# A change to a kernel

A Trainium2 kernel in Tile. Each change is traced through the code before it is run; then its result is given, and at the end why.

## The inputs

From the reference program:

~~~python
D_MODEL = 1024
BATCH = 1
SEQ = 512
DEPTH = 1
CHUNK = 64
POOL_WINDOWS = (2, 4, 8, 16)
N_POOL_GROUPS = len(POOL_WINDOWS)
POOL_WIDTH = D_MODEL // 2
POOL_GROUP_DIM = POOL_WIDTH // N_POOL_GROUPS
SSM_HEAD_DIM = 64
SSM_WIDTH = 3 * D_MODEL // 2
SSM_HEADS = SSM_WIDTH // SSM_HEAD_DIM
SSM_GROUPS = 4
SSM_STATE = 128
CONV_WIDTH = 4
MIX_WIDTH = POOL_WIDTH + SSM_WIDTH
CONV_CHANNELS = SSM_WIDTH + 2 * SSM_GROUPS * SSM_STATE
IN_PROJ_WIDTH = POOL_WIDTH + SSM_WIDTH + CONV_CHANNELS + SSM_HEADS
D_FF = 2816
FFN_RES_WEIGHT = 0.5
N_SUBLAYERS = 3
NORM_EPS = 1e-5
kernel_name = "hybrid_pool_ssd_macaron_adaln_block"
_first_inputs = setup_inputs
~~~

The reference program's inputs, by name, type and shape:

~~~text
x: float32 [1, 512, 1024]
c: float32 [1, 1024]
w_ada: float32 [1, 1024, 9216]
b_ada: float32 [1, 9216]
norm_g: float32 [1, 3, 1024]
ffn1_in: float32 [1, 1024, 5632]
ffn1_out: float32 [1, 2816, 1024]
w_in: float32 [1, 1024, 4632]
w_pool: float32 [1, 4, 128, 128]
pool_scale: float32 [1, 512]
conv_w: float32 [1, 4, 2560]
conv_b: float32 [1, 2560]
dt_bias: float32 [1, 24]
a_log: float32 [1, 24]
d_skip: float32 [1, 24]
ssm_norm_g: float32 [1, 1536]
w_out: float32 [1, 2048, 1024]
ffn2_in: float32 [1, 1024, 5632]
ffn2_out: float32 [1, 2816, 1024]
final_g: float32 [1024]
~~~

## The kernel

This version passes the check below.

~~~python
from contextlib import ExitStack
import numpy as np
import concourse.bass as bass
import concourse.tile as tile
from concourse import mybir
F32 = mybir.dt.float32
F32R = mybir.dt.float32r
I32 = mybir.dt.int32
AF = mybir.ActivationFunctionType
ALU = mybir.AluOpType
PSUM = bass.MemoryType.PSUM
P = 128
NT = 512
HT = 256
KD = 8
NPAIR = 22
PORTIONS = ((0, 8), (8, 16), (16, 22))
NHEAD = 24
NG = 4
NCHK = 4
EPS = 1e-5
NSTART = 3
RING = 6
RAW = 3
NBIG = 44
NTMP = 8
FULL = (0, NT)
HALVES = ((0, HT), (HT, NT))
C_C = 0
C_BADA = 8
C_NG = C_BADA + 72
C_FG = C_NG + 24
C_CW = C_FG + 8
C_CB = C_CW + 80
C_PS = C_CB + 20
C_SG = C_PS + 4
C_DS = C_SG + 12
C_DTB = C_DS + 12
C_AL = C_DTB + NHEAD
NVEC = C_AL + NHEAD
K_ID = 0
K_TRI = 128
K_MASK = 256
K_CNT = 768
K_SEL = 784
NCONST = K_SEL + NHEAD
class Weights:
    def __init__(self, nc, pool, units):
        self.nc, self.pool, self.units = nc, pool, units
        self.tiles = []
        self.used = 0
    def ensure(self, upto):
        nc = self.nc
        while len(self.tiles) < min(upto, len(self.units)):
            _, ap, n = self.units[len(self.tiles)]
            raw = self.pool.tile([P, 1024], F32, name="w_raw", tag="w_raw", bufs=RAW)
            lo = self.pool.tile([P, 1024], F32R, name="w_lo", tag="w_lo", bufs=RING)
            hi = self.pool.tile([P, 1024], F32R, name="w_hi", tag="w_hi", bufs=RING)
            nc.sync.dma_start(out=raw[:, :n], in_=ap)
            nc.scalar.copy(out=hi[:, :n], in_=raw[:, :n])
            nc.vector.tensor_tensor(out=lo[:, :n], in0=raw[:, :n], in1=hi[:, :n].bitcast(F32), op=ALU.subtract)
            self.tiles.append((hi, lo))
    def take(self, keys, ahead=RING):
        i = self.used
        self.ensure(max(i + len(keys), i + ahead))
        for j, key in enumerate(keys):
            assert self.units[i + j][0] == key, (self.units[i + j][0], key)
        self.used = i + len(keys)
        out = self.tiles[i:i + len(keys)]
        for j in range(i, i + len(keys)):
            self.tiles[j] = None
        return out
class Block:
    def __init__(self, ctx, tc, a):
        self.tc, self.nc, self.a = tc, tc.nc, a
        self.sb = ctx.enter_context(tc.tile_pool(name="sb", bufs=1))
        self.ps = ctx.enter_context(tc.tile_pool(name="ps", bufs=1, space=PSUM))
        self.W = Weights(self.nc, self.sb, self.plan())
        self.pending = None
    def big(self, dt=F32):
        return self.sb.tile([P, NT], dt, name="big", tag="big", bufs=NBIG)
    def tmp(self, dt=F32):
        return self.sb.tile([P, NT], dt, name="tmp", tag="tmp", bufs=NTMP)
    def bank(self, tag="mm"):
        return self.ps.tile([P, NT], F32, name="ps_" + tag, tag=tag, bufs={"mm": 4, "t": 2, "y": 2}[tag])
    def plan(self):
        a = self.a
        u = [(("s", k), a["w1s"][k], NSTART * 256) for k in range(KD)]
        def ffn(f, first):
            for pi, (p0, p1) in enumerate(PORTIONS):
                for j in range(max(p0, first), p1):
                    for ab in range(2):
                        u.append((("in", f, j, ab), a["ffn%d_in" % f][2 * j + ab], 1024))
                for m in range(KD):
                    u.append((("out", f, pi, m), a["ffn%d_out" % f][m, :, p0 * P:p1 * P], (p1 - p0) * P))
        def mix(t):
            u.append((("mix", t), a["w_in"][t], 1024))
        ffn(1, NSTART)
        for t in range(4):
            mix(t)
        u.append((("dt",), a["w_dt"], KD * NHEAD))
        for step in self.mixer_steps():
            if step[0] in ("conv", "z"):
                for t in self.mix_tiles(*step):
                    mix(t)
            elif step[0] == "out":
                k0, k1 = step[1], step[2]
                for m in range(KD):
                    u.append((("mo", k0, m), a["w_out"][m, :, k0 * P:k1 * P], (k1 - k0) * P))
        ffn(2, 0)
        return u
    @staticmethod
    def mixer_steps():
        return (("conv", 0), ("z", 0), ("ssd", 0), ("conv", 1), ("z", 1), ("out", 0, 7), ("ssd", 1),
                ("conv", 2), ("z", 2), ("ssd", 2), ("conv", 3), ("z", 3), ("ssd", 3), ("out", 7, 13), ("out", 13, 16))
    @staticmethod
    def mix_tiles(kind, g):
        if kind == "z":
            return [4 + 3 * g + i for i in range(3)]
        return [28 + g, 32 + g] + [16 + 3 * g + i for i in range(3)]
    def mm3(self, ps, w, wc, act, sl, first, last, mcols=P):
        hi, lo = w
        ahi, alo = act
        n = sl[1] - sl[0]
        s = slice(*sl)
        c = slice(wc * mcols, (wc + 1) * mcols)
        o = ps[0:mcols, 0:n]
        T = self.nc.tensor
        T.matmul(o, lhsT=hi[:, c], rhs=ahi[:, s], start=first, stop=False)
        T.matmul(o, lhsT=hi[:, c], rhs=alo[:, s], start=False, stop=False)
        T.matmul(o, lhsT=lo[:, c], rhs=ahi[:, s], start=False, stop=last)
    def split(self, src, hi, lo, sl=FULL):
        s = slice(*sl)
        n = sl[1] - sl[0]
        self.nc.scalar.copy(out=hi[:, s], in_=src[:, :n])
        self.nc.vector.tensor_tensor(out=lo[:, s], in0=src[:, :n], in1=hi[:, s].bitcast(F32), op=ALU.subtract)
    def rstd(self, acc, sl, count):
        nc, V = self.nc, self.nc.vector
        n = sl[1] - sl[0]
        ps = self.bank("t")
        nc.tensor.matmul(ps[:, :n], lhsT=self.ones, rhs=acc[:, sl[0]:sl[1]], start=True, stop=True)
        v, y, t, u = (self.tmp()[:, :n] for _ in range(4))
        V.tensor_scalar(out=v, in0=ps[:, :n], scalar1=1.0 / count, scalar2=EPS, op0=ALU.mult, op1=ALU.add)
        V.tensor_scalar(out=y.bitcast(I32), in0=v.bitcast(I32), scalar1=-0.5, scalar2=float(0x5F3759DF),
                        op0=ALU.mult, op1=ALU.add)
        V.tensor_tensor(out=t, in0=y, in1=y, op=ALU.mult)
        V.tensor_tensor(out=t, in0=t, in1=v, op=ALU.mult)
        V.tensor_scalar(out=u, in0=t, scalar1=0.375, scalar2=-1.25, op0=ALU.mult, op1=ALU.add)
        V.tensor_tensor(out=u, in0=u, in1=t, op=ALU.mult)
        V.scalar_tensor_tensor(out=y, in0=u, scalar=1.875, in1=y, op0=ALU.add, op1=ALU.mult)
        V.tensor_tensor(out=t, in0=y, in1=y, op=ALU.mult)
        V.scalar_tensor_tensor(out=t, in0=t, scalar=-0.5, in1=v, op0=ALU.mult, op1=ALU.mult)
        V.scalar_tensor_tensor(out=y, in0=t, scalar=1.5, in1=y, op0=ALU.add, op1=ALU.mult)
        return y
    def square_into(self, src, sl, acc, first):
        s = slice(*sl)
        if first:
            self.nc.scalar.activation(out=acc[:, s], in_=src, func=AF.Square)
            return
        q = self.tmp()[:, :sl[1] - sl[0]]
        self.nc.scalar.activation(out=q, in_=src, func=AF.Square)
        self.nc.vector.tensor_tensor(out=acc[:, s], in0=acc[:, s], in1=q, op=ALU.add)
    def ada_first(self, k):
        nc = self.nc
        pa = self.bank("t")
        for q in range(4):
            w = self.big()
            nc.sync.dma_start(out=w, in_=self.a["ada0"][k, q])
            for r in range(2):
                d = 2 * q + r
                o = 32 * (d % 4)
                nc.tensor.matmul(pa[o:o + 32, 0:HT], lhsT=self.sc32[:, d, :], rhs=w[:, r * HT:(r + 1) * HT],
                                 start=d < 4, stop=d >= 4)
        row = self.tmp()
        nc.scalar.copy(out=row[:, :HT], in_=pa[:, :HT])
        pt = self.bank("t")
        for j in range(2):
            nc.tensor.transpose(out=pt[:, j * P:(j + 1) * P], in_=row[:, j * P:(j + 1) * P], identity=self.ident)
        nc.vector.tensor_reduce(out=self.mod[:, 0:2, k],
                                in_=pt[:, :HT].rearrange("p (j q r) -> p j q r", j=2, r=32)[:, :, :, 0],
                                axis=mybir.AxisListType.X, op=ALU.add)
        nc.vector.tensor_tensor(out=self.mod[:, 0:2, k], in0=self.mod[:, 0:2, k], in1=self.bada[:, 0:2, k], op=ALU.add)
        nc.vector.scalar_tensor_tensor(out=self.gs[:, 0, k:k + 1], in0=self.mod[:, 1, k:k + 1], scalar=1.0,
                                       in1=self.ng[:, 0, k:k + 1], op0=ALU.add, op1=ALU.mult)
    def ada_rest(self):
        nc, V = self.nc, self.nc.vector
        for j in (2, 4, 3, 5, 7, 6, 8):
            row = None
            for h in range(2):
                acc = self.big()
                for q in range(KD):
                    w = self.big()
                    nc.sync.dma_start(out=w, in_=self.a["ada"][j - 2, h, q])
                    s = self.sc[:, q:q + 1]
                    if q == 0:
                        V.tensor_scalar(out=acc, in0=w, scalar1=s, scalar2=None, op0=ALU.mult)
                    else:
                        V.scalar_tensor_tensor(out=acc, in0=w, scalar=s, in1=acc, op0=ALU.mult, op1=ALU.add)
                    if q < KD - 1:
                        yield
                ps = self.bank("t")
                nc.tensor.matmul(ps[0:32, :], lhsT=self.ones[:, 0:32], rhs=acc, start=True, stop=True)
                row = self.tmp()
                nc.scalar.copy(out=row[0:1, :], in_=ps[0:1, :])
                nc.gpsimd.dma_start(out=self.mod[64 * h:64 * (h + 1), j, :],
                                    in_=row[0:1, :].rearrange("o (p k) -> o p k", k=KD))
                if h == 0:
                    yield
            m = self.mod[:, j, :]
            V.tensor_tensor(out=m, in0=m, in1=self.bada[:, j, :], op=ALU.add)
            sub, typ = divmod(j, 3)
            if typ == 1:
                V.scalar_tensor_tensor(out=self.gs[:, sub, :], in0=m, scalar=1.0, in1=self.ng[:, sub, :],
                                       op0=ALU.add, op1=ALU.mult)
            elif typ == 2 and sub != 1:
                V.tensor_scalar(out=m, in0=m, scalar1=0.5, scalar2=None, op0=ALU.mult)
            yield
    def pump(self, n):
        for _ in range(n):
            next(self.bg, None)
    def modulate(self, sub, k, sl, rs, h):
        nc = self.nc
        n = sl[1] - sl[0]
        t = self.tmp()[:, :n]
        nc.vector.tensor_tensor(out=t, in0=self.x[:, k, sl[0]:sl[1]], in1=rs, op=ALU.mult)
        h32 = self.tmp()[:, :n]
        nc.scalar.activation(out=h32, in_=t, func=AF.Identity, scale=self.gs[:, sub, k:k + 1],
                             bias=self.mod[:, 3 * sub, k:k + 1])
        self.split(h32, h[k][0], h[k][1], sl)
    def new_h(self):
        return [(self.big(F32R), self.big(F32R)) for _ in range(KD)]
    def norm_h(self, sub, halves=HALVES):
        h = self.new_h()
        for sl in halves:
            rs = self.rstd(self.sacc, sl, KD * P)
            for k in range(KD):
                self.modulate(sub, k, sl, rs, h)
        return h
    def add_out(self, ps, m, sl, gate, stats):
        n = sl[1] - sl[0]
        xs = self.x[:, m, sl[0]:sl[1]]
        self.nc.vector.scalar_tensor_tensor(out=xs, in0=ps[:, :n], scalar=self.mod[:, gate, m:m + 1], in1=xs,
                                            op0=ALU.mult, op1=ALU.add)
        if stats:
            self.square_into(xs, sl, self.sacc, m == 0)
    def out_proj(self, keys, acts, gate, last, late):
        nk = len(acts)
        full = KD - late if last else KD
        for m in range(full):
            (w,) = self.W.take(keys[m:m + 1])
            ps = self.bank()
            for k in range(nk):
                self.mm3(ps, w, k, acts[k], FULL, k == 0, k == nk - 1)
            self.add_out(ps, m, FULL, gate, last)
            self.pump(1)
        if full == KD:
            return
        ws = self.W.take(keys[full:])
        for sl in HALVES:
            for m in range(full, KD):
                ps = self.bank()
                for k in range(nk):
                    self.mm3(ps, ws[m - full], k, acts[k], sl, k == 0, k == nk - 1)
                self.add_out(ps, m, sl, gate, True)
    def glu(self, pa, pb, sl, g):
        nc = self.nc
        n = sl[1] - sl[0]
        sa = self.tmp()[:, :n]
        nc.scalar.activation(out=sa, in_=pa[:, :n], func=AF.Silu)
        g32 = self.tmp()[:, :n]
        nc.vector.tensor_tensor(out=g32, in0=sa, in1=pb[:, :n], op=ALU.mult)
        self.split(g32, g[0], g[1], sl)
    def new_act(self):
        return self.big(F32R), self.big(F32R)
    def pair(self, f, j, h, g):
        wa, wb = self.W.take([("in", f, j, 0), ("in", f, j, 1)])
        pa, pb = self.bank(), self.bank()
        for ps, w in ((pa, wa), (pb, wb)):
            for k in range(KD):
                self.mm3(ps, w, k, h[k], FULL, k == 0, k == KD - 1)
        self.glu(pa, pb, FULL, g)
    def pairs_by_halves(self, f, js, h, gs):
        ws = self.W.take([("in", f, j, ab) for j in js for ab in range(2)])
        for sl in HALVES:
            pss = [self.bank() for _ in ws]
            for k in range(KD):
                for ps, w in zip(pss, ws):
                    self.mm3(ps, w, k, h[k], sl, k == 0, k == KD - 1)
            for i, g in enumerate(gs):
                self.glu(pss[2 * i], pss[2 * i + 1], sl, g)
    def ffn(self, f, h, gate, first, pumps):
        for pi, (p0, p1) in enumerate(PORTIONS):
            gs = {j: self.new_act() for j in range(p0, p1)} if pi else self.g0
            j = p0 if pi else first
            while j < p1:
                if f == 2 and j == 0:
                    self.pairs_by_halves(f, (0, 1), h, (gs[0], gs[1]))
                    j = 2
                    continue
                self.pair(f, j, h, gs[j])
                self.pump(pumps)
                j += 1
            last = pi == len(PORTIONS) - 1
            self.out_proj([("out", f, pi, m) for m in range(KD)], [gs[j] for j in range(p0, p1)], gate, last, 4)
    def start(self):
        nc, sb, a = self.nc, self.sb, self.a
        V, S = nc.vector, nc.scalar
        vec = sb.tile([P, NVEC], F32, name="vec")
        nc.sync.dma_start(out=vec, in_=a["vec"])
        cst = sb.tile([P, NCONST], F32, name="cst")
        self.x = sb.tile([P, KD, NT], F32, name="x")
        for k in range(KD):
            nc.sync.dma_start(out=self.x[:, k, :], in_=a["x"][:, k, :])
        nc.gpsimd.dma_start(out=cst, in_=a["cst"])
        self.cst = cst
        self.vec = vec
        self.bada = vec[:, C_BADA:C_BADA + 72].rearrange("p (j k) -> p j k", k=KD)
        self.ng = vec[:, C_NG:C_NG + 24].rearrange("p (j k) -> p j k", k=KD)
        self.ident = cst[:, K_ID:K_ID + P]
        self.tri = cst[:, K_TRI:K_TRI + P]
        ones = sb.tile([P, P], F32, name="ones")
        V.memset(ones, 1.0)
        self.ones = ones
        self.sc = sb.tile([P, KD], F32, name="sc")
        S.activation(out=self.sc, in_=vec[:, C_C:C_C + KD], func=AF.Silu)
        self.sc32 = sb.tile([P, KD, 32], F32, name="sc32")
        V.tensor_copy(out=self.sc32, in_=self.sc.broadcast_to([P, KD, 32]))
        self.mod = sb.tile([P, 9, KD], F32, name="mod")
        self.gs = sb.tile([P, 3, KD], F32, name="gs")
        self.sacc = sb.tile([P, NT], F32, name="sacc")
        for k in range(KD):
            self.square_into(self.x[:, k, :], FULL, self.sacc, k == 0)
        rs = self.rstd(self.sacc, FULL, KD * P)
        h = self.new_h()
        pss = [self.bank() for _ in range(4)] + [self.bank("y") for _ in range(2)]
        for k in range(KD):
            self.ada_first(k)
            (w,) = self.W.take([("s", k)], ahead=1)
            self.modulate(0, k, FULL, rs, h)
            for i in range(2 * NSTART):
                self.mm3(pss[i], w, i, h[k], FULL, k == 0, k == KD - 1)
        self.g0 = {j: self.new_act() for j in range(*PORTIONS[0])}
        for j in range(NSTART):
            self.glu(pss[2 * j], pss[2 * j + 1], FULL, self.g0[j])
        self.bg = self.ada_rest()
        return h
    def mix_tile(self, t, h):
        (w,) = self.W.take([("mix", t)])
        ps = self.bank()
        for k in range(KD):
            self.mm3(ps, w, k, h[k], FULL, k == 0, k == KD - 1)
        return ps
    def pool_in(self, h):
        nc = self.nc
        ws = self.W.take([("mix", t) for t in range(4)])
        us = [self.big() for _ in range(4)]
        for sl in HALVES:
            pss = [self.bank() for _ in ws]
            for k in range(KD):
                for ps, w in zip(pss, ws):
                    self.mm3(ps, w, k, h[k], sl, k == 0, k == KD - 1)
            for ps, u in zip(pss, us):
                nc.scalar.copy(out=u[:, sl[0]:sl[1]], in_=ps[:, :HT])
        return us
    def pool_mix(self, us, acts):
        nc, V = self.nc, self.nc.vector
        for i, u in enumerate(us):
            win = 2 << i
            s, step = u, 1
            while step < win:
                d = self.tmp()
                V.tensor_tensor(out=d[:, step:], in0=s[:, step:], in1=s[:, :NT - step], op=ALU.add)
                V.tensor_copy(out=d[:, :step], in_=s[:, :step])
                s, step = d, 2 * step
            d = self.tmp()
            e = win - 1
            V.scalar_tensor_tensor(out=d[:, e:], in0=s[:, e:], scalar=1.0 / win, in1=u[:, e:],
                                   op0=ALU.mult, op1=ALU.subtract)
            V.tensor_tensor(out=d[:, :e], in0=s[:, :e], in1=self.cst[:, K_CNT:K_CNT + e], op=ALU.mult)
            V.tensor_tensor(out=d[:, :e], in0=d[:, :e], in1=u[:, :e], op=ALU.subtract)
            ps = self.bank("t")
            nc.tensor.matmul(ps, lhsT=self.wpool[:, i * P:(i + 1) * P], rhs=d, start=True, stop=True)
            m = self.tmp()
            nc.scalar.activation(out=m, in_=ps, func=AF.Identity, scale=self.vec[:, C_PS + i:C_PS + i + 1])
            self.split(m, *acts[i])
    def dt_all(self, h):
        nc, V, S, T = self.nc, self.nc.vector, self.nc.scalar, self.nc.tensor
        sb = self.sb
        (w,) = self.W.take([("dt",)])
        ps = self.bank()
        for k in range(KD):
            self.mm3(ps, w, k, h[k], FULL, k == 0, k == KD - 1, mcols=NHEAD)
        raw = self.tmp()
        S.copy(out=raw[0:NHEAD, :], in_=ps[0:NHEAD, :])
        pt = self.bank("t")
        NC = NCHK * NHEAD
        for c in range(NCHK):
            T.transpose(out=pt[:, c * NHEAD:(c + 1) * NHEAD], in_=raw[0:NHEAD, c * P:(c + 1) * P],
                        identity=self.ident[0:NHEAD, 0:NHEAD])
        def col(name):
            return sb.tile([P, NCHK, NHEAD], F32, name=name)
        def flat(t):
            return t.rearrange("p c h -> p (c h)")
        def rep(ap):
            return ap.rearrange("p (o h) -> p o h", o=1).broadcast_to([P, NCHK, NHEAD])
        ea = sb.tile([P, NHEAD], F32, name="ea")
        S.activation(out=ea, in_=self.vec[:, C_AL:C_AL + NHEAD], func=AF.Exp)
        xb, e, r, s, s2, p = (col("dt%d" % i) for i in range(6))
        V.tensor_tensor(out=xb, in0=pt[:, :NC].rearrange("p (c h) -> p c h", h=NHEAD),
                        in1=rep(self.vec[:, C_DTB:C_DTB + NHEAD]), op=ALU.add)
        V.scalar_tensor_tensor(out=e, in0=xb, scalar=-1.0, in1=xb, op0=ALU.mult, op1=ALU.min)
        S.activation(out=e, in_=e, func=AF.Exp)
        V.tensor_scalar(out=r, in0=e, scalar1=2.0, scalar2=None, op0=ALU.add)
        V.reciprocal(out=r, in_=r)
        V.tensor_tensor(out=s, in0=e, in1=r, op=ALU.mult)
        V.tensor_tensor(out=s2, in0=s, in1=s, op=ALU.mult)
        V.tensor_scalar(out=p, in0=s2, scalar1=1.0 / 15, scalar2=None, op0=ALU.mult)
        for n in (13, 11, 9, 7, 5, 3):
            V.scalar_tensor_tensor(out=p, in0=p, scalar=1.0 / n, in1=s2, op0=ALU.add, op1=ALU.mult)
        V.scalar_tensor_tensor(out=p, in0=p, scalar=1.0, in1=s, op0=ALU.add, op1=ALU.mult)
        V.tensor_scalar(out=xb, in0=xb, scalar1=0.0, scalar2=None, op0=ALU.max)
        self.dt = col("dt")
        V.scalar_tensor_tensor(out=self.dt, in0=p, scalar=2.0, in1=xb, op0=ALU.mult, op1=ALU.add)
        a2 = sb.tile([P, NCHK, 56], F32, name="a2")
        V.memset(a2, 0.0)
        for o in (0, 32):
            V.scalar_tensor_tensor(out=a2[:, :, o:o + NHEAD], in0=self.dt, scalar=-1.0, in1=rep(ea),
                                   op0=ALU.mult, op1=ALU.mult)
        pc = self.bank("t")
        T.matmul(pc[:, 0:NC], lhsT=self.tri, rhs=a2[:, :, 0:NHEAD], start=True, stop=True)
        pe = self.bank("t")
        T.matmul(pe[:, 0:NC], lhsT=self.ones, rhs=a2[:, :, 0:NHEAD], start=True, stop=True)
        self.ncs = col("ncs")
        S.mul(out=flat(self.ncs), in_=pc[:, 0:NC], mul=-1.0)
        self.dst = col("dst")
        V.tensor_tensor(out=flat(self.dst), in0=pe[:, 0:NC], in1=flat(self.ncs), op=ALU.add)
        S.activation(out=self.dst, in_=self.dst, func=AF.Exp)
        self.dec = col("dec")
        S.activation(out=flat(self.dec), in_=pe[:, 0:NC], func=AF.Exp)
        pr = self.bank("t")
        for c in range(NCHK):
            T.matmul(pr[0:56, c * P:(c + 1) * P], lhsT=a2[:, c, :], rhs=self.tri, start=True, stop=True)
        self.csr = sb.tile([56, NT], F32R, name="csr")
        S.copy(out=self.csr, in_=pr[0:56, :])
        V.tensor_tensor(out=self.csr[32:56, :], in0=pr[32:56, :], in1=self.csr[32:56, :].bitcast(F32),
                        op=ALU.subtract)
        self.sel = sb.tile([56, NHEAD], F32R, name="sel")
        S.copy(out=self.sel, in_=self.cst[0:56, K_SEL:K_SEL + NHEAD])
        self.selp = sb.tile([56, NHEAD, 64], F32R, name="selp")
        V.tensor_copy(out=self.selp, in_=self.cst[0:56, K_SEL:K_SEL + NHEAD].broadcast_to([56, NHEAD, 64]))
        self.maskr = sb.tile([P, NT], F32R, name="maskr")
        S.copy(out=self.maskr, in_=self.cst[:, K_MASK:K_MASK + NT])
        self.idr = sb.tile([P, P], F32R, name="idr")
        S.copy(out=self.idr, in_=self.ident)
    def conv(self, g, h):
        nc, V, S = self.nc, self.nc.vector, self.nc.scalar
        outs = []
        for t in self.mix_tiles("conv", g):
            i = t - 16
            ps = self.mix_tile(t, h)
            acc = self.tmp()
            def tap(j):
                return self.vec[:, C_CW + 4 * i + j:C_CW + 4 * i + j + 1]
            S.activation(out=acc, in_=ps, func=AF.Identity, scale=tap(3), bias=self.vec[:, C_CB + i:C_CB + i + 1])
            for s in range(1, 4):
                V.scalar_tensor_tensor(out=acc[:, s:], in0=ps[:, :NT - s], scalar=tap(3 - s), in1=acc[:, s:],
                                       op0=ALU.mult, op1=ALU.add)
            o = self.big()
            S.activation(out=o, in_=acc, func=AF.Silu)
            outs.append(o)
        return outs
    def ssd(self, g, bc, xss, zs, acts):
        nc, V, S, T = self.nc, self.nc.vector, self.nc.scalar, self.nc.tensor
        bt, ct = bc
        def c_(c):
            return slice(c * P, (c + 1) * P)
        pt = self.bank("t")
        for c in range(NCHK):
            T.transpose(out=pt[:, c_(c)], in_=bt[:, c_(c)], identity=self.ident)
        btok = self.big()
        S.copy(out=btok, in_=pt)
        pt = self.bank("t")
        for c in range(NCHK):
            T.matmul(pt[:, c_(c)], lhsT=bt[:, c_(c)], rhs=ct[:, c_(c)], start=True, stop=True)
        sc = self.big()
        S.copy(out=sc, in_=pt)
        ys = []
        acc = self.big()
        for i in range(3):
            h0 = 6 * g + 2 * i
            xs = xss[i]
            def heads(t, c0=0, c1=NCHK):
                return t[:, c0:c1, h0:h0 + 2].broadcast_to([P, c1 - c0, 2, 64])
            def v4(t):
                return t.rearrange("p (c h d) -> p c h d", h=2, d=64)
            pt = self.bank("t")
            for c in range(NCHK):
                T.transpose(out=pt[:, c_(c)], in_=xs[:, c_(c)], identity=self.ident)
            xd = self.big()
            V.tensor_tensor(out=v4(xd), in0=v4(pt), in1=heads(self.dt), op=ALU.mult)
            xe = self.big()
            V.tensor_tensor(out=v4(xe[:, :3 * P]), in0=v4(xd[:, :3 * P]), in1=heads(self.dst, 0, 3), op=ALU.mult)
            pst = self.bank("t")
            for c in range(3):
                T.matmul(pst[:, c_(c)], lhsT=btok[:, c_(c)], rhs=xe[:, c_(c)], start=True, stop=True)
            st = self.big()
            S.copy(out=st[:, c_(0)], in_=pst[:, c_(0)])
            for c in (1, 2):
                V.tensor_tensor(out=v4(st[:, c_(c)]), in0=v4(st[:, c_(c - 1)]), in1=heads(self.dec, c, c + 1),
                                op=ALU.mult)
                V.tensor_tensor(out=st[:, c_(c)], in0=st[:, c_(c)], in1=pst[:, c_(c)], op=ALU.add)
            yd = self.bank("y")
            for r in range(2):
                hd = h0 + r
                pd = self.bank("t")
                T.matmul(pd, lhsT=self.idr, rhs=self.maskr, start=True, stop=False)
                T.matmul(pd, lhsT=self.sel[:, hd:hd + 1].broadcast_to([56, P]), rhs=self.csr, start=False, stop=True)
                e = self.big()
                for c in range(NCHK):
                    S.activation(out=e[:, c_(c)], in_=pd[:, c_(c)], func=AF.Exp, bias=self.ncs[:, c, hd:hd + 1])
                m = self.big()
                V.tensor_tensor(out=m, in0=e, in1=sc, op=ALU.mult)
                for c in range(NCHK):
                    T.matmul(yd[64 * r:64 * (r + 1), c_(c)], lhsT=xd[:, c * P + 64 * r:c * P + 64 * (r + 1)],
                             rhs=m[:, c_(c)], start=True, stop=True)
            yo = self.bank("y")
            for c in range(3):
                T.matmul(yo[:, c_(c)], lhsT=st[:, c_(c)], rhs=ct[:, c_(c + 1)], start=True, stop=True)
            pe = self.bank("t")
            T.matmul(pe[:, :3 * P], lhsT=self.selp[:, h0:h0 + 2, :], rhs=self.csr[:, P:], start=True, stop=True)
            ec = self.tmp()
            S.activation(out=ec[:, :3 * P], in_=pe[:, :3 * P], func=AF.Exp)
            y = self.big()
            q = 3 * g + i
            V.scalar_tensor_tensor(out=y, in0=xs, scalar=self.vec[:, C_DS + q:C_DS + q + 1], in1=yd,
                                   op0=ALU.mult, op1=ALU.add)
            V.tensor_tensor(out=ec[:, :3 * P], in0=ec[:, :3 * P], in1=yo[:, :3 * P], op=ALU.mult)
            V.tensor_tensor(out=y[:, P:], in0=y[:, P:], in1=ec[:, :3 * P], op=ALU.add)
            V.tensor_tensor(out=y, in0=y, in1=zs[i], op=ALU.mult)
            self.square_into(y, FULL, acc, i == 0)
            ys.append(y)
        rs = self.rstd(acc, FULL, 3 * P)
        for i, y in enumerate(ys):
            q = 3 * g + i
            V.scalar_tensor_tensor(out=y, in0=y, scalar=self.vec[:, C_SG + q:C_SG + q + 1], in1=rs,
                                   op0=ALU.mult, op1=ALU.mult)
            self.split(y, *acts[i])
    def mixer(self, h):
        nc, sb = self.nc, self.sb
        self.wpool = sb.tile([P, NT], F32, name="wpool")
        nc.gpsimd.dma_start(out=self.wpool, in_=self.a["w_pool"])
        us = self.pool_in(h)
        self.dt_all(h)
        acts = {i: self.new_act() for i in range(4)}
        self.pool_mix(us, acts)
        conv, z = {}, {}
        for step in self.mixer_steps():
            kind, g = step[0], step[1]
            if kind == "conv":
                conv[g] = self.conv(g, h)
            elif kind == "z":
                z[g] = []
                for t in self.mix_tiles("z", g):
                    ps = self.mix_tile(t, h)
                    o = self.big()
                    nc.scalar.activation(out=o, in_=ps, func=AF.Silu)
                    z[g].append(o)
                self.pump(2)
            elif kind == "ssd":
                o = [self.new_act() for _ in range(3)]
                for i in range(3):
                    acts[4 + 3 * g + i] = o[i]
                self.ssd(g, conv[g][:2], conv[g][2:], z[g], o)
            else:
                k0, k1 = step[1], step[2]
                last = k1 == 16
                self.out_proj([("mo", k0, m) for m in range(KD)], [acts[k] for k in range(k0, k1)], 5, last, 4)
    def finish(self):
        nc = self.nc
        for sl in HALVES:
            s = slice(*sl)
            rs = self.rstd(self.sacc, sl, KD * P)
            for k in range(KD):
                o = self.x[:, k, s]
                nc.vector.scalar_tensor_tensor(out=o, in0=o, scalar=self.vec[:, C_FG + k:C_FG + k + 1], in1=rs,
                                               op0=ALU.mult, op1=ALU.mult)
                nc.sync.dma_start(out=self.a["out"][:, k, s], in_=o)
    def run(self):
        h = self.start()
        self.ffn(1, h, 2, NSTART, 4)
        self.pump(1000)
        h = self.norm_h(1)
        self.mixer(h)
        h = self.norm_h(2)
        self.g0 = {j: self.new_act() for j in range(*PORTIONS[0])}
        self.ffn(2, h, 8, 0, 0)
        self.finish()
def constants():
    c = np.zeros((P, NCONST), np.float32)
    c[:, K_ID:K_ID + P] = np.eye(P)
    m, l = np.arange(P)[:, None], np.arange(P)[None, :]
    c[:, K_TRI:K_TRI + P] = m <= l
    c[:, K_MASK:K_MASK + NT] = np.tile(np.where(m <= l, 0.0, -1e30), (1, NCHK))
    c[:, K_CNT:K_CNT + 16] = 1.0 / np.arange(1, 17)
    for h in range(NHEAD):
        c[[h, 32 + h], K_SEL + h] = 1.0
    return c
def arrange(inputs):
    v = {n: np.asarray(a) for n, a in inputs.items()}
    a = {}
    a["x"] = v["x"][0].T.reshape(KD, P, NT).transpose(1, 0, 2)
    def cols(t):
        return t.reshape(-1, P).T
    vec = [cols(v["c"][0]), cols(v["b_ada"][0]), cols(v["norm_g"][0].reshape(-1)), cols(v["final_g"]),
           v["conv_w"][0].reshape(4, 20, P).transpose(2, 1, 0).reshape(P, 80), cols(v["conv_b"][0]),
           cols(v["pool_scale"][0]), cols(v["ssm_norm_g"][0]), cols(np.repeat(v["d_skip"][0], 64)),
           np.tile(v["dt_bias"][0], (P, 1)), np.tile(v["a_log"][0], (P, 1))]
    a["vec"] = np.concatenate(vec, axis=1)
    assert a["vec"].shape == (P, NVEC)
    a["cst"] = constants()
    wa = v["w_ada"][0].reshape(KD, P, 9, KD, P)
    a["ada0"] = wa[:, :, 0:2].transpose(3, 1, 0, 2, 4).reshape(KD, P, 4, NT).transpose(0, 2, 1, 3)
    a["ada"] = wa[:, :, 2:].transpose(2, 0, 1, 4, 3).reshape(7, KD, P, 2, NT).transpose(0, 3, 1, 2, 4)
    def w_in(t):
        t = t[0].reshape(KD, P, 2, NPAIR, P)
        return t.transpose(3, 2, 1, 0, 4).reshape(2 * NPAIR, P, KD * P)
    def w_out(t):
        return t[0].reshape(-1, P, KD, P).transpose(2, 1, 0, 3).reshape(KD, P, -1)
    a["ffn1_in"] = w_in(v["ffn1_in"])
    a["w1s"] = a["ffn1_in"][:2 * NSTART].reshape(2 * NSTART, P, KD, P).transpose(2, 1, 0, 3).reshape(KD, P, -1)
    a["ffn2_in"] = w_in(v["ffn2_in"])
    a["ffn1_out"] = w_out(v["ffn1_out"])
    a["ffn2_out"] = w_out(v["ffn2_out"])
    a["w_out"] = w_out(v["w_out"])
    wi = v["w_in"][0]
    a["w_in"] = wi[:, :36 * P].reshape(KD, P, 36, P).transpose(2, 1, 0, 3).reshape(36, P, KD * P)
    a["w_dt"] = wi[:, 36 * P:].reshape(KD, P, NHEAD).transpose(1, 0, 2).reshape(P, KD * NHEAD)
    a["w_pool"] = v["w_pool"][0].transpose(1, 0, 2).reshape(P, NT)
    return {n: np.ascontiguousarray(t) for n, t in a.items()}
def kernel(**inputs):
    import concourse.bacc as bacc
    from concourse.bass_utils import run_bass_kernel_spmd
    nc = bacc.Bacc("TRN2", target_bir_lowering=False, num_devices=1)
    arrays, aps = {}, {}
    for name, t in arrange(inputs).items():
        arrays["in_%s_dram" % name] = t
        aps[name] = nc.dram_tensor("in_%s_dram" % name, t.shape, mybir.dt.from_np(t.dtype), kind="ExternalInput").ap()
    aps["out"] = nc.dram_tensor("out_0_dram", (P, KD, NT), F32, kind="ExternalOutput").ap()
    with tile.TileContext(nc) as tc, ExitStack() as ctx:
        Block(ctx, tc, aps).run()
    r = run_bass_kernel_spmd(nc, [arrays], core_ids=[0])
    out = r.results[0]["out_0_dram"]
    return np.ascontiguousarray(out.transpose(1, 0, 2).reshape(KD * P, NT).T)[None]
~~~

## The check

Each version is built for the chip and then run in the instruction-level simulator with its race detector on. The run must end, and the outputs must be finite and agree with the reference within bounds. A version can fail by a data race, a semaphore race, a deadlock, NaN or inf, wrong values, a read of memory that it has not written, or a refusal by the build. The simulator fills memory that was never written with NaN and refuses most reads of bytes that still belong to an earlier tile. Tile gives a tile its slot at its first write; tiles of one tag take their slots in the order in which the code first writes them, while other ready work may be reordered; a deadlock over slots is found when the kernel is built.

## Change 1, to the kernel above

~~~diff
--- before.py
+++ after.py
@@ -37,12 +37,12 @@
 C_DS = C_SG + 12
 C_DTB = C_DS + 12
 C_AL = C_DTB + NHEAD
-NVEC = C_AL + NHEAD
-K_ID = 0
-K_TRI = 128
-K_MASK = 256
-K_CNT = 768
-K_SEL = 784
+C_ID = C_AL + NHEAD
+NVEC = C_ID + P
+K_TRI = 0
+K_MASK = 128
+K_CNT = 640
+K_SEL = 656
 NCONST = K_SEL + NHEAD
 class Weights:
     def __init__(self, nc, pool, units):
@@ -134,20 +134,24 @@
         n = sl[1] - sl[0]
         self.nc.scalar.copy(out=hi[:, s], in_=src[:, :n])
         self.nc.vector.tensor_tensor(out=lo[:, s], in0=src[:, :n], in1=hi[:, s].bitcast(F32), op=ALU.subtract)
-    def rstd(self, acc, sl, count):
+    def rstd(self, acc, sl, count, act=False):
         nc, V = self.nc, self.nc.vector
         n = sl[1] - sl[0]
         ps = self.bank("t")
         nc.tensor.matmul(ps[:, :n], lhsT=self.ones, rhs=acc[:, sl[0]:sl[1]], start=True, stop=True)
         v, y, t, u = (self.tmp()[:, :n] for _ in range(4))
         V.tensor_scalar(out=v, in0=ps[:, :n], scalar1=1.0 / count, scalar2=EPS, op0=ALU.mult, op1=ALU.add)
-        V.tensor_scalar(out=y.bitcast(I32), in0=v.bitcast(I32), scalar1=-0.5, scalar2=float(0x5F3759DF),
-                        op0=ALU.mult, op1=ALU.add)
-        V.tensor_tensor(out=t, in0=y, in1=y, op=ALU.mult)
-        V.tensor_tensor(out=t, in0=t, in1=v, op=ALU.mult)
-        V.tensor_scalar(out=u, in0=t, scalar1=0.375, scalar2=-1.25, op0=ALU.mult, op1=ALU.add)
-        V.tensor_tensor(out=u, in0=u, in1=t, op=ALU.mult)
-        V.scalar_tensor_tensor(out=y, in0=u, scalar=1.875, in1=y, op0=ALU.add, op1=ALU.mult)
+        if act:
+            nc.scalar.activation(out=u, in_=ps[:, :n], func=AF.Ln, scale=1.0 / count, bias=self.eps)
+            nc.scalar.activation(out=y, in_=u, func=AF.Exp, scale=-0.5)
+        else:
+            V.tensor_scalar(out=y.bitcast(I32), in0=v.bitcast(I32), scalar1=-0.5, scalar2=float(0x5F3759DF),
+                            op0=ALU.mult, op1=ALU.add)
+            V.tensor_tensor(out=t, in0=y, in1=y, op=ALU.mult)
+            V.tensor_tensor(out=t, in0=t, in1=v, op=ALU.mult)
+            V.tensor_scalar(out=u, in0=t, scalar1=0.375, scalar2=-1.25, op0=ALU.mult, op1=ALU.add)
+            V.tensor_tensor(out=u, in0=u, in1=t, op=ALU.mult)
+            V.scalar_tensor_tensor(out=y, in0=u, scalar=1.875, in1=y, op0=ALU.add, op1=ALU.mult)
         V.tensor_tensor(out=t, in0=y, in1=y, op=ALU.mult)
         V.scalar_tensor_tensor(out=t, in0=t, scalar=-0.5, in1=v, op0=ALU.mult, op1=ALU.mult)
         V.scalar_tensor_tensor(out=y, in0=t, scalar=1.5, in1=y, op0=ALU.add, op1=ALU.mult)
@@ -160,17 +164,21 @@
         q = self.tmp()[:, :sl[1] - sl[0]]
         self.nc.scalar.activation(out=q, in_=src, func=AF.Square)
         self.nc.vector.tensor_tensor(out=acc[:, s], in0=acc[:, s], in1=q, op=ALU.add)
-    def ada_first(self, k):
+    def ada_load(self, k):
+        ws = []
+        for q in range(4):
+            w = self.big()
+            self.nc.sync.dma_start(out=w, in_=self.a["ada0"][k, q])
+            ws.append(w)
+        self.W.ensure(k + 1)
+        return ws
+    def ada_first(self, k, ws):
         nc = self.nc
         pa = self.bank("t")
-        for q in range(4):
-            w = self.big()
-            nc.sync.dma_start(out=w, in_=self.a["ada0"][k, q])
-            for r in range(2):
-                d = 2 * q + r
-                o = 32 * (d % 4)
-                nc.tensor.matmul(pa[o:o + 32, 0:HT], lhsT=self.sc32[:, d, :], rhs=w[:, r * HT:(r + 1) * HT],
-                                 start=d < 4, stop=d >= 4)
+        for d in range(KD):
+            o = 32 * (d % 4)
+            nc.tensor.matmul(pa[o:o + 32, 0:HT], lhsT=self.sc32[:, d, :],
+                             rhs=ws[d // 2][:, (d % 2) * HT:(d % 2 + 1) * HT], start=d < 4, stop=d >= 4)
         row = self.tmp()
         nc.scalar.copy(out=row[:, :HT], in_=pa[:, :HT])
         pt = self.bank("t")
@@ -199,11 +207,15 @@
                     if q < KD - 1:
                         yield
                 ps = self.bank("t")
-                nc.tensor.matmul(ps[0:32, :], lhsT=self.ones[:, 0:32], rhs=acc, start=True, stop=True)
+                for i in range(4):
+                    nc.tensor.matmul(ps[32 * i:32 * (i + 1), 0:P], lhsT=self.ones[:, 0:32],
+                                     rhs=acc[:, i * P:(i + 1) * P], start=True, stop=True)
                 row = self.tmp()
-                nc.scalar.copy(out=row[0:1, :], in_=ps[0:1, :])
-                nc.gpsimd.dma_start(out=self.mod[64 * h:64 * (h + 1), j, :],
-                                    in_=row[0:1, :].rearrange("o (p k) -> o p k", k=KD))
+                nc.scalar.copy(out=row[:, 0:P], in_=ps[:, 0:P])
+                for i in range(4):
+                    o = 64 * h + 16 * i
+                    nc.gpsimd.dma_start(out=self.mod[o:o + 16, j, :],
+                                        in_=row[32 * i:32 * i + 1, 0:P].rearrange("o (p k) -> o p k", k=KD))
                 if h == 0:
                     yield
             m = self.mod[:, j, :]
@@ -231,10 +243,11 @@
         return [(self.big(F32R), self.big(F32R)) for _ in range(KD)]
     def norm_h(self, sub, halves=HALVES):
         h = self.new_h()
-        for sl in halves:
-            rs = self.rstd(self.sacc, sl, KD * P)
-            for k in range(KD):
-                self.modulate(sub, k, sl, rs, h)
+        with self.tc.high_priority():
+            for sl in halves:
+                rs = self.rstd(self.sacc, sl, KD * P)
+                for k in range(KD):
+                    self.modulate(sub, k, sl, rs, h)
         return h
     def add_out(self, ps, m, sl, gate, stats):
         n = sl[1] - sl[0]
@@ -252,7 +265,7 @@
             for k in range(nk):
                 self.mm3(ps, w, k, acts[k], FULL, k == 0, k == nk - 1)
             self.add_out(ps, m, FULL, gate, last)
-            self.pump(1)
+            self.pump(3)
         if full == KD:
             return
         ws = self.W.take(keys[full:])
@@ -298,7 +311,7 @@
                     j = 2
                     continue
                 self.pair(f, j, h, gs[j])
-                self.pump(pumps)
+                self.pump(pumps + (pi == 0))
                 j += 1
             last = pi == len(PORTIONS) - 1
             self.out_proj([("out", f, pi, m) for m in range(KD)], [gs[j] for j in range(p0, p1)], gate, last, 4)
@@ -306,21 +319,24 @@
         nc, sb, a = self.nc, self.sb, self.a
         V, S = nc.vector, nc.scalar
         vec = sb.tile([P, NVEC], F32, name="vec")
-        nc.sync.dma_start(out=vec, in_=a["vec"])
         cst = sb.tile([P, NCONST], F32, name="cst")
+        self.wpool = sb.tile([P, NT], F32, name="wpool")
         self.x = sb.tile([P, KD, NT], F32, name="x")
         for k in range(KD):
             nc.sync.dma_start(out=self.x[:, k, :], in_=a["x"][:, k, :])
-        nc.gpsimd.dma_start(out=cst, in_=a["cst"])
+            if k == 0:
+                nc.sync.dma_start(out=vec, in_=a["vec"])
         self.cst = cst
         self.vec = vec
         self.bada = vec[:, C_BADA:C_BADA + 72].rearrange("p (j k) -> p j k", k=KD)
         self.ng = vec[:, C_NG:C_NG + 24].rearrange("p (j k) -> p j k", k=KD)
-        self.ident = cst[:, K_ID:K_ID + P]
+        self.ident = vec[:, C_ID:C_ID + P]
         self.tri = cst[:, K_TRI:K_TRI + P]
         ones = sb.tile([P, P], F32, name="ones")
         V.memset(ones, 1.0)
         self.ones = ones
+        self.eps = sb.tile([P, 1], F32, name="eps")
+        V.memset(self.eps, EPS)
         self.sc = sb.tile([P, KD], F32, name="sc")
         S.activation(out=self.sc, in_=vec[:, C_C:C_C + KD], func=AF.Silu)
         self.sc32 = sb.tile([P, KD, 32], F32, name="sc32")
@@ -330,11 +346,17 @@
         self.sacc = sb.tile([P, NT], F32, name="sacc")
         for k in range(KD):
             self.square_into(self.x[:, k, :], FULL, self.sacc, k == 0)
-        rs = self.rstd(self.sacc, FULL, KD * P)
+        rs = self.rstd(self.sacc, FULL, KD * P, act=True)
         h = self.new_h()
         pss = [self.bank() for _ in range(4)] + [self.bank("y") for _ in range(2)]
+        loads = [self.ada_load(k) for k in range(2)]
+        self.ada_first(0, loads[0])
+        self.ada_first(1, loads[1])
         for k in range(KD):
-            self.ada_first(k)
+            if k + 2 < KD:
+                self.ada_first(k + 2, self.ada_load(k + 2))
+            else:
+                self.W.ensure(KD + 3 * (k + 3 - KD))
             (w,) = self.W.take([("s", k)], ahead=1)
             self.modulate(0, k, FULL, rs, h)
             for i in range(2 * NSTART):
@@ -342,6 +364,8 @@
         self.g0 = {j: self.new_act() for j in range(*PORTIONS[0])}
         for j in range(NSTART):
             self.glu(pss[2 * j], pss[2 * j + 1], FULL, self.g0[j])
+        nc.sync.dma_start(out=cst, in_=a["cst"])
+        nc.sync.dma_start(out=self.wpool, in_=a["w_pool"])
         self.bg = self.ada_rest()
         return h
     def mix_tile(self, t, h):
@@ -547,8 +571,6 @@
             self.split(y, *acts[i])
     def mixer(self, h):
         nc, sb = self.nc, self.sb
-        self.wpool = sb.tile([P, NT], F32, name="wpool")
-        nc.gpsimd.dma_start(out=self.wpool, in_=self.a["w_pool"])
         us = self.pool_in(h)
         self.dt_all(h)
         acts = {i: self.new_act() for i in range(4)}
@@ -587,7 +609,7 @@
                 nc.sync.dma_start(out=self.a["out"][:, k, s], in_=o)
     def run(self):
         h = self.start()
-        self.ffn(1, h, 2, NSTART, 4)
+        self.ffn(1, h, 2, NSTART, 3)
         self.pump(1000)
         h = self.norm_h(1)
         self.mixer(h)
@@ -597,7 +619,6 @@
         self.finish()
 def constants():
     c = np.zeros((P, NCONST), np.float32)
-    c[:, K_ID:K_ID + P] = np.eye(P)
     m, l = np.arange(P)[:, None], np.arange(P)[None, :]
     c[:, K_TRI:K_TRI + P] = m <= l
     c[:, K_MASK:K_MASK + NT] = np.tile(np.where(m <= l, 0.0, -1e30), (1, NCHK))
@@ -614,7 +635,8 @@
     vec = [cols(v["c"][0]), cols(v["b_ada"][0]), cols(v["norm_g"][0].reshape(-1)), cols(v["final_g"]),
            v["conv_w"][0].reshape(4, 20, P).transpose(2, 1, 0).reshape(P, 80), cols(v["conv_b"][0]),
            cols(v["pool_scale"][0]), cols(v["ssm_norm_g"][0]), cols(np.repeat(v["d_skip"][0], 64)),
-           np.tile(v["dt_bias"][0], (P, 1)), np.tile(v["a_log"][0], (P, 1))]
+           np.tile(v["dt_bias"][0], (P, 1)), np.tile(v["a_log"][0], (P, 1)),
+           np.eye(P, dtype=np.float32)]
     a["vec"] = np.concatenate(vec, axis=1)
     assert a["vec"].shape == (P, NVEC)
     a["cst"] = constants()
@@ -646,7 +668,7 @@
         arrays["in_%s_dram" % name] = t
         aps[name] = nc.dram_tensor("in_%s_dram" % name, t.shape, mybir.dt.from_np(t.dtype), kind="ExternalInput").ap()
     aps["out"] = nc.dram_tensor("out_0_dram", (P, KD, NT), F32, kind="ExternalOutput").ap()
-    with tile.TileContext(nc) as tc, ExitStack() as ctx:
+    with tile.TileContext(nc) as tc, tc.manual_schedule(engines={mybir.EngineType.SP}), ExitStack() as ctx:
         Block(ctx, tc, aps).run()
     r = run_bass_kernel_spmd(nc, [arrays], core_ids=[0])
     out = r.results[0]["out_0_dram"]
~~~

### Trace

1. The hunks, in order.
- Constants: `C_ID` is appended to `vec`, and the `K_*` offsets move down by 128.
- `rstd`: gains `act`, an `AF.Ln`/`AF.Exp` path on ScalarE over tmp tiles `u` and `y`, reading PSUM tag `t`.
- `ada_load`/`ada_first`: the loads into `big` and `W.ensure` are separated from the matmuls.
- `ada_rest`: one 512-column matmul becomes four 128-column ones in four quadrants; one gpsimd DMA becomes four.
- `norm_h`: wrapped in `high_priority`.
- Pump counts: `pump(3)` in `out_proj`, `pumps + (pi == 0)` in `ffn`, and 3 passed for `ffn(1, …)`.
- `start`: DMA order changes, new tile `eps`, `wpool` and `cst` loaded at the end, ada loads two steps ahead.
- `mixer`: drops its `wpool` load. `constants` and `arrange` move the identity.
- `manual_schedule(engines={SP})`: the SP queue follows code order.

2. Offsets. C_AL = 264, so `C_ID` = 288 and `NVEC` = 416. The concatenated columns are 8+72+24+8+80+20+4+12+12+24+24 = 288, then `np.eye` gives 128, so the assertion holds and the identity sits where `vec[:, C_ID:C_ID + P]` reads. In `cst`: tri 0..127, mask 128..639, counts 640..655, sel 656..679, `NCONST` = 680. `c[:, K_CNT:K_CNT + 16]` ends exactly at `K_SEL`. No overlap.

3. Space. `vec` grows by 512 bytes per partition and `cst` shrinks by 512; `wpool` only moves. The new tile is `eps`, 4 bytes before padding. In bytes: big 90112, tmp 16384, weights 61440, x 16384, vec 1664, cst 2720, wpool 2048, ones 512, sc 32, sc32 1024, mod 288, gs 96, sacc 2048, ten dt columns 3840, ea 96, a2 896, csr 2048, sel 96, selp 6144, maskr 2048, idr 512. The sum is 210432. The Trainium skill's SBUF page gives about 208 KiB usable, 212992 bytes. Rounding every small tile and `eps` to 128 bytes adds about 500, which still fits.

4. Does every moved read have a writer first? `ident` is first read by the transposes in `ada_first`, after the `vec` DMA issued at k == 0. `cst` and `wpool` are written by the two DMAs at the end of `start`. Their first data reads are in `pool_mix` and `dt_all`, inside `mixer`. `self.tri = cst[...]` earlier only forms an access pattern. `eps` is set by `V.memset(self.eps, EPS)` before `rstd(..., act=True)`. Closed.

5. The `act` path. ps holds the sum of squares on all partitions. `u = Ln(ps/1024 + eps)` and `y = Exp(-0.5 u)`, which is v to the power −0.5. The three lines left outside the branch do one Newton step with v, so table error of `Exp` is squared down. v is at least 1e-5, so `Ln` is finite. ScalarE may read PSUM, and a [P,1] bias is a normal operand. VectorE (`v`) and ScalarE (`u`) both read the same bank; the PSUM page says two such reads at once collide, but Tile's bank tracking serialises two engines on one bank. First writes among the tmp tiles now run v, u, y, t; only four of eight slots are taken. Closed.

6. `ada_first`. For d = 0..3 the quadrants 0, 32, 64, 96 get start=True; d = 4..7 accumulate on the same quadrants. `ws[d // 2]` with half `d % 2` matches the old q, r. For d = 5: `ws[2]`, columns 256..511, the old q = 2, r = 1. The PSUM page says the zero region covers only the quadrants written, so the four starts do not clear each other. `row` and `pt` are unchanged.

7. `ada_rest`. Four matmuls write `ps[32i:32i+32, 0:P]`, all starting, one per quadrant. Together they fill 128 partitions, so `row[:, 0:P]` copies only written data. Partition 32i holds acc sums for columns 128i..128i+127. Column index is p*8 + k, so those are p = 16i..16i+15. The DMA target `mod[64h+16i : +16, j, :]` agrees; last case h = 1, i = 3: 112..127. Each DMA moves 128 elements on both sides. Matmul sizes: lhsT 128×32, rhs 128×128, output at starts 0/32/64/96, all legal.

8. Is modulation j ready, in code order, before its reader? Each j consumes 16 advances: 7 + 1 for h = 0, 7 + 1 for h = 1. Before the first `out_proj` of ffn 1, pairs j = 3..7 pump 3+1 = 4 each, 20 in total. So `mod[:, 2]`, its bias and its 0.5 factor are emitted before `add_out` with gate 2. All seven j need 112. Pumps: 20 + 24 + 24 + 24 + 18 + 12 = 122, and `pump(1000)` follows. Later pumps in mixer and ffn 2 meet an exhausted generator through `next(self.bg, None)`. Closed.

9. Weights in `start` under fixed SP order. `ada_load(0)` ensures 1, `ada_load(1)` ensures 2. At k = 0 it ensures 3; at k = 5 it ensures 8. At k = 6: 8 + 3*1 = 11. At k = 7: 8 + 3*2 = 14. Unit 13's hi/lo take the ring slot of unit 7, since 13 − 6 = 7, but unit 7 is consumed by the matmuls of k = 7, later in the code. Does this lock? The SP part is only the raw DMA of 13, which needs raw slot 10; that is freed by the copies of unit 10, which need unit 4 released at k = 4. So SP does not stop there on unit 7. The copy of unit 13 on ScalarE must wait for the k = 7 matmuls, which need `modulate(0, 7)` on ScalarE and VectorE. Only SP is held to code order, so these ready instructions may go ahead. They use tags `tmp` and `big`, not `w_hi`/`w_lo`, and unit 7's own copies precede unit 13's. No cycle.

10. Steady state. `pair` takes two keys and ensures i + 6: unit i + 5 takes the slot of i − 1, already consumed. Four-key takes also give i + 6. A raw DMA of i + 5 needs the copies of i + 2, hence the release of i − 4. Nothing points forward in code.

11. `big` slots with SP blocking. An ada `w` DMA that waits for a slot now holds all later weight DMAs. In `start`, h takes 16 and at most about 12 ada tiles are pending, under 44. In ffn 1 portion 0: h 16, g 16, acc 1, w 1, leaving about 10. In portion 1 the old g tiles end with `out_proj`, before the new ones are first written. So a slot always frees through work whose DMAs are earlier on SP. Final output DMAs are last on SP. Closed.

12. `tmp` and tag `t`. In `start`, y of `rstd` stays live through k = 7, with row, t and h32 passing through the other seven. Tag `t` has two banks: pa is freed by the row copy, pt by the reduce. `high_priority` in `norm_h` adds no access; dependences on `mod` and `sacc` remain, and first writes per tag keep code order. How `high_priority` and `manual_schedule` act internally is not printed.

13. Weighing. No fault was found. The riskiest new access is the prefetch of unit 13 ahead of unit 7's use under the fixed SP order; it closes because the raw DMA waits only on unit 10's copies and ScalarE is not in `engines={mybir.EngineType.SP}`. The remaining doubt is a slot deadlock at build. The forecast is a pass.

Verdict before the run: it passes the check (chance of passing: 83 in 100).

### Result

The version passed the check.

## Why change 1 passed

A near version read memory that it had not written, or went out of bounds:

~~~text
RuntimeError: Attempt to read data for sbuf tensor mod_84 (id: 14) accessed memory that's partially uninitialized
~~~

From that version to this one:

~~~diff
--- before.py
+++ after.py
@@ -312,5 +312,5 @@
                     continue
                 self.pair(f, j, h, gs[j])
-                self.pump(pumps)
+                self.pump(pumps + (pi == 0))
                 j += 1
             last = pi == len(PORTIONS) - 1
~~~

The weak place is the gate. `add_out` reads `scalar=self.mod[:, gate, m:m + 1]` with gate 2, and that row is built piecewise by `ada_rest`, which advances only when pumped.

One modulation takes 16 advances: for each half, seven yields in the q loop and one at its end. Only advance 16 emits the second half's DMAs into `mod` partitions 64 to 127, the bias add and the 0.5 factor.

Portion 0 of ffn 1 runs pairs 3 to 7. With `self.pump(pumps + (pi == 0))` and 3 passed, that gives 5 × 4 = 20 advances before the first `add_out`, so `mod[:, 2, :]` is complete.

The near version had `self.pump(pumps)`: 15 advances, one short. Only partitions 0 to 63 of row 2 had been written when the code reached `add_out`. This fits the message's "partially uninitialized" `mod`; the message does not name the reader, but outside `ada_rest` the `add_out` calls of ffn 1 are the only readers, before `pump(1000)`, of a row that `ada_rest` fills.

The deciding rule is that Tile traces dependencies in the order in which the code emits accesses: a value must be emitted before its reader, since a later write cannot be what that read waits for. The kernel before the change passed 4, also 20 advances. The later `pump(3)` comes after `add_out`, so it could not help the first read.

The trace in hindsight. Step 8 decided it: "pump 3+1 = 4 each, 20 in total" against 16 advances per modulation, and it covers exactly the lines where the near version differs. Recounted, 20 + 24 + 24 + 24 + 18 + 12 = 122 against 112 also holds, as does the 210432-byte sum. Step 8 did not give the margin: four advances above 16, where 3 per pair gives 15.

Step 12 rested on the unprinted working of `high_priority` and `manual_schedule`. The pass settles the doubt about a slot deadlock at build and shows no space refusal. What the ordering does on a chip is not run.

To carry over. When a change alters how often a generator of background work is advanced, count the advances made before the first reader of each value it produces and compare them with the number that value needs, not just with the total.
